# A change to a kernel

A Trainium2 kernel in Tile for eight cores. Each change is traced through the code before it is run; then its result is given, and at the end why.

## The inputs

From the reference program:

~~~python
D_MODEL = 1024
BATCH = 1
SEQ = 256
DEPTH = 2
N_MIXERS = 4
D_FF = 2816
BLOCK = 128
LN_EPS = 1e-5
RMS_EPS = 1e-6
NEG = -1e30
SWA_HEADS = 16
SWA_KV_HEADS = 4
SWA_HEAD_DIM = 64
SWA_WINDOW = 128
MLA_HEADS = 16
MLA_Q_LORA = 768
MLA_KV_LORA = 256
MLA_NOPE = 64
MLA_ROPE = 32
MLA_V = 64
ROPE_THETA = 10000.0
DSA_HEADS = 16
DSA_KV_HEADS = 4
DSA_HEAD_DIM = 64
IDX_HEADS = 8
IDX_DIM = 64
IDX_TOPK = 256
SB_HEADS = 16
SB_HEAD_DIM = 64
ALPHA = (2.0 * DEPTH) ** 0.25
BETA = (8.0 * DEPTH) ** -0.25
kernel_name = "interleaved_hybrid_swa_mla_dsa_stickbreak_macaron"
_drawn_inputs = setup_float32
def setup_float32(seed: int = 0) -> dict:
    key = jax.random.key(0)
    ks = iter(jax.random.split(key, 32))
    def dense(shape, fan_in, scale=1.0):
        return jax.random.normal(next(ks), shape, jnp.float32) * (scale * fan_in ** -0.5)
    def gain(shape):
        return 1.0 + 0.02 * jax.random.normal(next(ks), shape, jnp.float32)
    nA, nB, nC, nD = (_n_layers_of(m) for m in range(N_MIXERS))
    D = D_MODEL
    a_in = (SWA_HEADS + 2 * SWA_KV_HEADS) * SWA_HEAD_DIM
    b_in = MLA_Q_LORA + MLA_KV_LORA + MLA_ROPE
    c_in = (DSA_HEADS + 2 * DSA_KV_HEADS) * DSA_HEAD_DIM + IDX_HEADS * IDX_DIM + IDX_DIM + IDX_HEADS
    d_in = 3 * SB_HEADS * SB_HEAD_DIM
    return {
        "x": jax.random.normal(next(ks), (BATCH, SEQ, D), jnp.float32),
        "ffn1_w_gu": dense((DEPTH, D, 2 * D_FF), D),
        "ffn1_w_down": dense((DEPTH, D_FF, D), D_FF, BETA),
        "ffn2_w_gu": dense((DEPTH, D, 2 * D_FF), D),
        "ffn2_w_down": dense((DEPTH, D_FF, D), D_FF, BETA),
        "ln_g": gain((DEPTH, 3, D)),
        "ln_b": 0.02 * jax.random.normal(next(ks), (DEPTH, 3, D), jnp.float32),
        "a_w_in": dense((nA, D, a_in), D),
        "a_sinks": jax.random.normal(next(ks), (nA, SWA_HEADS), jnp.float32),
        "a_w_o": dense((nA, SWA_HEADS * SWA_HEAD_DIM, D), SWA_HEADS * SWA_HEAD_DIM, BETA),
        "b_w_in": dense((nB, D, b_in), D),
        "b_q_norm": gain((nB, MLA_Q_LORA)),
        "b_w_uq": dense((nB, MLA_Q_LORA, MLA_HEADS * (MLA_NOPE + MLA_ROPE)), MLA_Q_LORA),
        "b_kv_norm": gain((nB, MLA_KV_LORA)),
        "b_w_ukv": dense((nB, MLA_KV_LORA, MLA_HEADS * (MLA_NOPE + MLA_V)), MLA_KV_LORA),
        "b_w_o": dense((nB, MLA_HEADS * MLA_V, D), MLA_HEADS * MLA_V, BETA),
        "c_w_in": dense((nC, D, c_in), D),
        "c_w_o": dense((nC, DSA_HEADS * DSA_HEAD_DIM, D), DSA_HEADS * DSA_HEAD_DIM, BETA),
        "d_w_in": dense((nD, D, d_in), D),
        "d_w_o": dense((nD, SB_HEADS * SB_HEAD_DIM, D), SB_HEADS * SB_HEAD_DIM, BETA),
    }
def setup_float32(seed=0):
    import zlib
    import numpy as np
    out = dict(_drawn_inputs(seed))
    spreads = {}
    factors = {'a_sinks': 4.178, 'b_q_norm': 8.0, 'b_kv_norm': 8.0}
    for name, (base, spread) in spreads.items():
        noise = np.random.default_rng([zlib.crc32(name.encode()), seed]).standard_normal(out[name].shape)
        drawn = base * np.exp(spread * noise) if base else spread * noise
        out[name] = __import__('jax').numpy.asarray(drawn.astype(out[name].dtype))
    for name, factor in factors.items():
        out[name] = (out[name] * factor).astype(out[name].dtype)
    return out
def setup_inputs():
    return {k: jnp.asarray(v).astype(jnp.bfloat16) for k, v in setup_float32(0).items()}
~~~

## The kernel

This version passes the check below.

~~~python
import numpy as np
import concourse.bass as bass
from concourse import mybir
BF = mybir.dt.bfloat16
F32 = mybir.dt.float32
I32 = mybir.dt.int32
ALU = mybir.AluOpType
ACT = mybir.ActivationFunctionType
CORES = ("core_a", "core_b", "hbm")
ALPHA = (2.0 * 2) ** 0.25
LN_EPS = 1e-5
RMS_EPS = 1e-6
NEG = -1e30
FS = 352
KT = 8
def input_shard_spec():
    return {
        "ffn1_w_down": (None, CORES, None),
        "ffn2_w_down": (None, CORES, None),
        "a_sinks": (None, CORES),
        "a_w_o": (None, CORES, None),
        "b_w_uq": (None, None, CORES),
        "b_w_ukv": (None, None, CORES),
        "b_w_o": (None, CORES, None),
    }
def _tables():
    f = np.float32
    import ml_dtypes
    b16 = ml_dtypes.bfloat16
    slopes = np.array([2.0 ** (-8.0 * (i + 1) / 16) for i in range(16)], f)
    qi = np.arange(128)[:, None]
    kj = np.arange(256)[None, :]
    dist = qi + 128 - kj
    ok = (dist >= 0) & (dist < 128)
    bias = np.where(ok[None], -slopes[:, None, None] * dist[None].astype(f), f(NEG)).astype(f)
    bias = bias.reshape(8, 2, 128, 256).transpose(0, 2, 1, 3).copy()
    causal = np.where(dist >= 0, f(0), f(NEG)).astype(f)
    sel = np.zeros((8, 128, 16), f)
    for r in range(8):
        sel[r, 16 * r + np.arange(16), np.arange(16)] = 1
    mask = np.zeros((128, 2, 16), f)
    for p in range(128):
        mask[p, 0, p % 16] = 0.25
        mask[p, 1, p % 16] = 1.0
    bfc = np.concatenate([np.eye(128, dtype=f), mask.reshape(128, 32), np.zeros((128, 128), f)], 1)
    for i in range(32):
        bfc[i, 160 + 64 + i] = 1
        bfc[i, 160 + 96 + i] = 1
        bfc[32 + i, 160 + 64 + i] = 1
        bfc[32 + i, 160 + 96 + i] = 1
    pos = np.arange(256, dtype=f)
    inv = (10000.0 ** (-np.arange(0, 32, 2, dtype=f) / f(32))).astype(f)
    ang = pos[:, None] * inv[None]
    cos, sin = np.cos(ang).astype(f), np.sin(ang).astype(f)
    sc = f(96.0 ** -0.5)
    cs = np.full((128, 256), sc, f)
    cs[64:80] = cs[80:96] = cos.T * sc
    cs[96:112] = -sin.T * sc
    cs[112:128] = sin.T * sc
    kr = np.zeros((8, 32, 2, 2, 16), f)
    for r in range(8):
        for h in range(2):
            t = 128 * h + 16 * r + np.arange(16)
            kr[r, 0:16, 0, h] = kr[r, 16:32, 0, h] = cos[t].T
            kr[r, 0:16, 1, h] = -sin[t].T
            kr[r, 16:32, 1, h] = sin[t].T
    fc = np.concatenate([cs, causal], 1)
    return dict(bias=bias.reshape(8 * 128, 512), sel=sel.reshape(8 * 128, 16).astype(b16), bfc=bfc.astype(b16),
                fc=fc, kr=kr.reshape(8 * 32, 64))
def kernel(tc, ins, outs):
    nc = tc.nc
    out = outs[0]
    G = [list(range(8))]
    T = {k: nc.inline_tensor(v, name="tab_" + k) for k, v in _tables().items()}
    pid = nc.sync.partition_id()
    from contextlib import ExitStack
    with ExitStack() as es:
        wp = es.enter_context(tc.sbuf_pool(name="wts", bufs=1))
        ex = es.enter_context(tc.sbuf_pool(name="exch", bufs=1))
        wk = es.enter_context(tc.sbuf_pool(name="work", bufs=2))
        ps = es.enter_context(tc.psum_pool(name="ps", bufs=1))
        def pst(shape, tag, bufs, dt=F32):
            return ps.tile(shape, dt, tag=tag, name=tag, bufs=bufs)
        def wt(shape, name, dt=BF):
            return wp.tile(shape, dt, name=name)
        xs = wt([128, 2, 1024], "xs")
        bfc = wt([128, 288], "bfc")
        ident = bfc[:, 0:128]
        mask = [bfc[:, 128:144], bfc[:, 144:160]]
        emap = bfc[0:64, 160:288]
        selt = wt([128, 16], "selt")
        vecs = wt([104, 128], "vecs")
        gu = [wt([128, KT, 2, FS], f"gu{i}") for i in range(4)]
        dn = [wt([128, 3, 1024], f"dn{i}") for i in range(4)]
        aq = wt([128, KT, 128], "aq")
        ak = wt([128, KT, 2, 64], "ak")
        av = wt([128, KT, 64], "av")
        awo = wt([128, 1024], "awo")
        biasA = wt([128, 2, 256], "biasA", F32)
        sinkb = wt([128, 2], "sinkb")
        fc = wt([128, 512], "fc", F32)
        cs, causal = fc[:, 0:256], fc[:, 256:512]
        krt = wt([32, 2, 2, 16], "krt", F32)
        bw = wt([128, KT, 1088], "bw")
        uqs = wt([128, 6, 192], "uqs")
        ukvs = wt([128, 2, 256], "ukvs")
        bwo = wt([128, 1024], "bwo")
        gate = [None]
        def ld(o, i, eng=None):
            d = (eng or nc.sync).dma_start(out=o, in_=i)
            if gate[0] is not None:
                tc.add_manual_dep(d.ins, gate[0].ins.name, mybir.DependencyInfo(mybir.DependencyClass.Sync, mybir.DependencyReason.DATA), reason="paced load")
        def kp(ap):
            return ap.rearrange("(k p) f -> p k f", p=128)
        def gu_piece(i, c, n):
            l, src = i // 2, ins[("ffn1", "ffn2")[i % 2] + "_w_gu"]
            st = KT // n
            for g in range(2):
                ld(gu[i][:, c * st:(c + 1) * st, g, :], kp(src[l, c * st * 128:(c + 1) * st * 128, bass.ds(pid * FS + g * 8 * FS, FS)]))
        def dn_piece(i, m):
            l, src = i // 2, ins[("ffn1", "ffn2")[i % 2] + "_w_down"]
            M = 128 if m < 2 else 96
            ld(dn[i][0:M, m, :], src[l, 128 * m:128 * m + M, :])
        def L(f, *a):
            return lambda: f(*a)
        kvh = nc.sync.snap(pid // 2)
        aw = ins["a_w_in"]
        loads = {
            "aq": lambda: ld(aq[:], kp(aw[0, :, bass.ds(pid * 128, 128)])),
            "ak": lambda: ld(ak[:, :, 0, :], kp(aw[0, :, bass.ds(kvh * 64 + 1024, 64)])),
            "av": lambda: ld(av[:], kp(aw[0, :, bass.ds(kvh * 64 + 1280, 64)])),
            "awo": lambda: ld(awo[:], ins["a_w_o"][0, :, :]),
            "bias": lambda: ld(biasA[:].rearrange("p h k -> p (h k)"), T["bias"][bass.ds(pid * 128, 128), :]),
            "fc": lambda: ld(fc[:], T["fc"][:, :]),
            "krt": lambda: ld(krt[:].rearrange("p a b c -> p (a b c)"), T["kr"][bass.ds(pid * 32, 32), :]),
            "uq": lambda: ld(uqs[:], kp(ins["b_w_uq"][0, :, :])),
            "ukv": lambda: ld(ukvs[:], kp(ins["b_w_ukv"][0, :, :])),
            "bwo": lambda: ld(bwo[:], ins["b_w_o"][0, :, :]),
        }
        for k in range(KT):
            loads[f"bw{k}"] = L(lambda k: ld(bw[:, k, 0:1056], ins["b_w_in"][0, 128 * k:128 * k + 128, :]), k)
        for i in range(4):
            for c in range(4):
                loads[f"gu{i}.{c}"] = L(gu_piece, i, c, 4)
            for m in range(3):
                loads[f"dn{i}.{m}"] = L(dn_piece, i, m)
        rx2 = [[ex.tile([128, 1024], BF, name=f"rx{s}_{h}") for h in range(2)] for s in range(2)]
        rx = [rx2[s % 2] for s in range(6)]
        agA = [[ex.tile([128, 8, 8, 16], BF, name=f"ag{s}_{h}") for h in range(2)] for s in range(2)]
        agM = [ex.tile([128, 8, 11, 16], BF, name=f"agm_{h}") for h in range(2)]
        ag = [agA[0], agA[1], agA[0], agM, agA[1]]
        fin = [ex.tile([128, 1024], BF, name=f"fin{h}") for h in range(2)]
        pay = []
        for h in range(2):
            p = ex.tile([128, 11, 16], BF, name=f"pay{h}")
            nc.gpsimd.memset(p[:], 0.0)
            pay.append(p)
        ones = wt([128, 128], "ones")
        nc.gpsimd.memset(ones[:], 1.0)
        onesd = wt([128, 128], "onesd")
        nc.gpsimd.memset(onesd[:], 1.0 / 1024)
        alltiles = [t[:] for row in [*rx2, *agA, agM, fin] for t in row]
        cc = es.enter_context(tc.collective(replica_groups=G, shared_outs=alltiles, sems=24))
        sem_i = [0]
        def send(dst, src, **pat):
            s = cc.sems[sem_i[0]]
            sem_i[0] += 1
            inc = cc.remote_dma_broadcast_einops(dst[:], src[:], remote_sem=s, **pat)
            cc.wait_inc(s, inc, acquire=[dst[:]])
        for h in range(2):
            ld(xs[:, h, :], ins["x"][0, 128 * h:128 * h + 128, :])
        ld(bfc[:], T["bfc"][:, :], nc.scalar)
        gu_piece(0, 0, 4)
        ld(selt[:], T["sel"][bass.ds(pid * 128, 128), :])
        for c in range(1, 4):
            gu_piece(0, c, 4)
        for m in range(3):
            dn_piece(0, m)
        for k, lo, n in (("ln_g", 0, 48), ("ln_b", 48, 48), ("b_q_norm", 96, 6), ("b_kv_norm", 102, 2)):
            v = ins[k][:, :, :] if n == 48 else ins[k][:, :]
            ld(vecs[lo:lo + n, :], v.flatten().rearrange("(a p) -> a p", p=128), nc.scalar)
        ld(sinkb[:], ins["a_sinks"][0:1, :].broadcast_to([128, 2]), nc.scalar)
        vT = wt([128, 104], "vT", F32)
        nsink = wt([128, 2], "nsink", F32)
        uq = wt([128, 6, 2, 128], "uq")
        uqv = uqs[:].rearrange("p k (h f) -> p k h f", h=2)
        wkn = wt([128, 2, 2, 128], "wkn")
        ukv4 = ukvs[:].rearrange("p k (h f) -> p k h f", h=2)
        def prep_vecs():
            vps = pst([128, 104], "a", 1, BF)
            nc.tensor.transpose(vps[:], vecs[:], ident[0:104, 0:104])
            nc.scalar.copy(vT[:], vps[:])
            nc.gpsimd.tensor_scalar(nsink[:], sinkb[:], -1.0, None, ALU.mult)
        def prep_swa():
            nc.gpsimd.tensor_copy(ak[:, :, 1, :], ak[:, :, 0, :])
        def prep_mla():
            nc.gpsimd.memset(wkn[:], 0.0)
            nc.gpsimd.tensor_copy(bw[:, :, 1056:1072], bw[:, :, 1040:1056])
            nc.gpsimd.tensor_copy(bw[:, :, 1072:1088], bw[:, :, 1024:1040])
            nc.gpsimd.tensor_copy(wkn[:, :, :, 0:64], ukv4[:, :, :, 0:64])
            nc.gpsimd.tensor_copy(uq[:, :, :, 96:112], uqv[:, :, :, 80:96])
            nc.gpsimd.tensor_copy(uq[:, :, :, 112:128], uqv[:, :, :, 64:80])
            nc.gpsimd.tensor_copy(uq[:, :, :, 0:96], uqv)
        res = [None, None]
        xT = [wt([128, KT, 128], f"xT{h}") for h in range(2)]
        def prologue(h):
            tp = pst([128, KT, 128], "d", 2, BF)
            for k in range(KT):
                nc.tensor.transpose(tp[:, k, :], xs[:, h, 128 * k:128 * k + 128], ident)
            nc.vector.tensor_copy(xT[h][:, 0:4, :], tp[:, 0:4, :])
            nc.scalar.copy(xT[h][:, 4:8, :], tp[:, 4:8, :])
        def own_residual(h):
            rp = pst([128, KT, 16], "y", 1)
            for k in range(KT):
                nc.tensor.matmul(rp[:, k, :], lhsT=xs[:, h, 128 * k:128 * k + 128], rhs=selt[:], start=True, stop=True)
            r = wk.tile([128, KT, 16], F32, name=f"res{h}")
            nc.scalar.copy(r[:], rp[:])
            res[h] = r
        first = [None]
        def mm(*a, **k):
            i = nc.tensor.matmul(*a, **k)
            if first[0] is None:
                first[0] = i
            return i
        def partial_out(s, h, pd):
            sb = wk.tile([128, 1024], BF, name=f"part{h}", bufs=1)
            nc.scalar.copy(sb[:, 0:512], pd[0][:])
            nc.vector.tensor_copy(sb[:, 512:1024], pd[1][:])
            send(rx[s][h], sb, rearrange="R (S a) f -> S (R a) f")
        MS = [128, 128, 96]
        def act_tile(g, m):
            M = MS[m]
            th = wk.tile([128, 128], F32, name="th", bufs=3)
            nc.scalar.activation(th[0:M, :], g[0:M, 0, :], ACT.Tanh, scale=0.5)
            w = wk.tile([128, 128], F32, name="w", bufs=3)
            nc.vector.scalar_tensor_tensor(w[0:M, :], th[0:M, :], 1.0, g[0:M, 0, :], ALU.add, ALU.mult)
            ht = wk.tile([128, 128], BF, name="ht", bufs=6)
            nc.vector.tensor_tensor(ht[0:M, :], w[0:M, :], g[0:M, 1, :], ALU.mult)
            return ht
        def ffn(i, s, h, x, k_outer=False):
            hts = []
            if k_outer:
                gs = [pst([128, 2, 128], "g", 3) for _ in range(3)]
                for k in range(KT):
                    for m in range(3):
                        for e in range(2):
                            mm(gs[m][0:MS[m], e, :], lhsT=gu[i][:, k, e, 128 * m:128 * m + MS[m]], rhs=x(k), start=(k == 0 and e == 0), stop=(k == KT - 1 and e == 1))
                hts = [act_tile(gs[m], m) for m in range(3)]
                yield
            else:
                for m in range(3):
                    g = pst([128, 2, 128], "g", 3)
                    for e in range(2):
                        for k in range(KT):
                            mm(g[0:MS[m], e, :], lhsT=gu[i][:, k, e, 128 * m:128 * m + MS[m]], rhs=x(k), start=(k == 0), stop=(k == KT - 1))
                    hts.append(act_tile(g, m))
                    yield
            pd = [pst([128, 512], "d", 2) for _ in range(2)]
            for ms in ((0, 1), (2,)):
                for n in range(2):
                    for m in ms:
                        mm(pd[n][:], lhsT=hts[m][0:MS[m], :], rhs=dn[i][0:MS[m], m, 512 * n:512 * n + 512], start=(m == 0), stop=(m == 2))
            partial_out(s, h, pd)
            yield
        def rsqrt_half(hv, n):
            y = wk.tile([128, n], F32, name=f"nr_y{n}", bufs=6)
            nc.vector.tensor_scalar(y[:].bitcast(I32), hv[:].bitcast(I32), -0.5, float(0x5EF759DF), ALU.mult, ALU.add)
            for _ in range(2):
                a = wk.tile([128, n], F32, name=f"nr_a{n}", bufs=4)
                nc.vector.tensor_tensor(a[:], y[:], y[:], ALU.mult)
                b = wk.tile([128, n], F32, name=f"nr_b{n}", bufs=4)
                nc.vector.tensor_tensor(b[:], a[:], hv[:], ALU.mult)
                y2 = wk.tile([128, n], F32, name=f"nr_y{n}", bufs=6)
                nc.vector.scalar_tensor_tensor(y2[:], b[:], 1.5, y[:], ALU.subtract, ALU.mult)
                y = y2
            return y
        def reduce_partials(s, h, mk):
            yp = pst([128, KT, 16], "y", 1)
            for k in range(KT):
                mm(yp[:, k, :], lhsT=rx[s][h][:, 128 * k:128 * k + 128], rhs=mk, start=True, stop=True)
            y = wk.tile([128, KT, 16], F32, name="y")
            nc.vector.scalar_tensor_tensor(y[:], res[h][:], ALPHA, yp[:], ALU.mult, ALU.add)
            yy = wk.tile([128, KT, 2, 16], BF, name="yy")
            nc.scalar.copy(yy[:, :, 0, :], y[:])
            nc.vector.scalar_tensor_tensor(yy[:, :, 1, :], y[:], 0.5, y[:], ALU.mult, ALU.mult)
            return y, yy
        def normalize(h, y, yy, li):
            st = pst([128, 2, 16], "s", 1)
            for k in range(KT):
                mm(st[:], lhsT=onesd[:], rhs=yy[:, k, :, :], start=(k == 0), stop=(k == KT - 1))
            msq = wk.tile([128, 16], F32, name="msq")
            nc.scalar.activation(msq[:], st[:, 0, :], ACT.Square, scale=0.5 ** 0.5)
            cen = wk.tile([128, KT, 16], F32, name="cen")
            nc.vector.tensor_tensor(cen[:], y[:], st[:, 0:1, :].broadcast_to([128, KT, 16]), ALU.subtract)
            gv = vT[:, 8 * li:8 * li + 8].unsqueeze(2).broadcast_to([128, KT, 16])
            bv = vT[:, 48 + 8 * li:56 + 8 * li].unsqueeze(2).broadcast_to([128, KT, 16])
            cg = wk.tile([128, KT, 16], F32, name="cg")
            nc.gpsimd.tensor_tensor(cg[:], cen[:], gv, ALU.mult)
            hv = wk.tile([128, 16], F32, name="hv")
            nc.vector.scalar_tensor_tensor(hv[:], st[:, 1, :], 0.5 * LN_EPS, msq[:], ALU.add, ALU.subtract)
            rstd = rsqrt_half(hv, 16)
            xn = wk.tile([128, KT, 16], F32, name="xn")
            nc.vector.tensor_tensor(xn[:], cg[:], rstd[:].unsqueeze(1).broadcast_to([128, KT, 16]), ALU.mult)
            return xn, bv
        def norm_send(s, h, mk, li):
            y, yy = reduce_partials(s, h, mk)
            yield
            xn, bv = normalize(h, y, yy, li)
            xb = wk.tile([128, KT, 16], BF, name="xb")
            nc.vector.tensor_tensor(xb[:], xn[:], bv, ALU.add)
            send(ag[s][h], xb, repeat="R p k a -> S p R k a")
            r = wk.tile([128, KT, 16], F32, name=f"res{h}")
            nc.gpsimd.tensor_tensor(r[:], xn[:], bv, ALU.add)
            res[h] = r
            yield
        def norm_mla(s, h, mk, li):
            y, yy = reduce_partials(s, h, mk)
            yield
            xn, bv = normalize(h, y, yy, li)
            r = wk.tile([128, KT, 16], F32, name=f"res{h}")
            nc.vector.tensor_tensor(r[:], xn[:], bv, ALU.add)
            res[h] = r
            xo = wk.tile([128, KT, 2, 16], BF, name="xo")
            nc.vector.tensor_copy(xo[:, :, 0, :], r[:])
            nc.vector.tensor_tensor(xo[:, :, 1, :], r[:], xo[:, :, 0, :], ALU.subtract)
            yield
            cp = pst([128, 10, 2, 16], "a", 1)
            for t in range(10):
                c0, M = (128 * t, 128) if t < 8 else (1024 + 32 * (t - 8), 32)
                for k in range(KT):
                    mm(cp[0:M, t], lhsT=bw[:, k, c0:c0 + M], rhs=xo[:, k], start=(k == 0), stop=(k == KT - 1))
            cl = wk.tile([128, 10, 16], F32, name="cl")
            nc.scalar.copy(cl[:, 0:8], cp[:, 0:8, 1, :])
            nc.scalar.copy(cl[0:32, 8:10], cp[0:32, 8:10, 1, :])
            c = wk.tile([128, 10, 16], F32, name="c")
            nc.vector.tensor_tensor(c[:, 0:8], cl[:, 0:8], cp[:, 0:8, 0, :], ALU.add)
            sq = wk.tile([128, KT, 16], BF, name="sq")
            nc.vector.tensor_tensor(sq[:], c[:, 0:8], c[:, 0:8], ALU.mult)
            cgm = wk.tile([128, KT, 16], F32, name="cgm")
            nc.gpsimd.tensor_tensor(cgm[:], c[:, 0:8], vT[:, 96:104].unsqueeze(2).broadcast_to([128, KT, 16]), ALU.mult)
            nc.vector.tensor_tensor(c[0:32, 8:10], cl[0:32, 8:10], cp[0:32, 8:10, 0, :], ALU.add)
            yield
            sp = pst([128, 2, 16], "s", 1)
            for t in range(6):
                mm(sp[:, 0, :], lhsT=ones[:], rhs=sq[:, t, :], start=(t == 0), stop=(t == 5))
            for t in range(6, 8):
                mm(sp[:, 1, :], lhsT=ones[:], rhs=sq[:, t, :], start=(t == 6), stop=(t == 7))
            hr = wk.tile([128, 32], F32, name="hr")
            nc.vector.tensor_scalar(hr[:, 0:16], sp[:, 0, :], 0.5 / 768, 0.5 * RMS_EPS, ALU.mult, ALU.add)
            nc.vector.tensor_scalar(hr[:, 16:32], sp[:, 1, :], 0.5 / 256, 0.5 * RMS_EPS, ALU.mult, ALU.add)
            kr = wk.tile([32, 3, 16], F32, name="kr")
            nc.gpsimd.tensor_tensor(kr[:, 0:2], c[0:32, 8:10], krt[:, :, h, :], ALU.mult)
            nc.gpsimd.tensor_tensor(kr[:, 2], kr[:, 0], kr[:, 1], ALU.add)
            nc.gpsimd.tensor_copy(pay[h][0:32, 10, :], kr[:, 2])
            klo = wk.tile([32, 16], F32, name="klo")
            nc.gpsimd.tensor_tensor(klo[:], kr[:, 2], pay[h][0:32, 10, :], ALU.subtract)
            nc.gpsimd.tensor_copy(pay[h][32:64, 10, :], klo[:])
            rr = rsqrt_half(hr, 32)
            ckf = wk.tile([128, 2, 16], F32, name="ckf")
            nc.vector.tensor_tensor(ckf[:], cgm[:, 6:8], rr[:, 16:32].unsqueeze(1).broadcast_to([128, 2, 16]), ALU.mult)
            nc.scalar.copy(pay[h][:, 6:8], ckf[:])
            nc.vector.tensor_tensor(pay[h][:, 0:6], cgm[:, 0:6], rr[:, 0:16].unsqueeze(1).broadcast_to([128, 6, 16]), ALU.mult)
            nc.vector.tensor_tensor(pay[h][:, 8:10], ckf[:], pay[h][:, 6:8], ALU.subtract)
            send(ag[s][h], pay[h], repeat="R p k a -> S p R k a")
            yield
        def softmax_pv(h, S, bias, init, V, wo, s, sink):
            nk = h + 1
            P = wk.tile([128, 2, 256], BF, name="P")
            for hd in range(2):
                sb = wk.tile([128, 256], F32, name="sb", bufs=4)
                nm = wk.tile([128, 1], F32, name="nm", bufs=4)
                nc.vector.tensor_tensor_reduce(sb[:, 0:128 * nk], S[hd][:, 0:128 * nk], bias(hd), -1.0, init(hd), ALU.add, ALU.min, nm[:])
                sm = wk.tile([128, 1], F32, name="sm", bufs=4)
                pu = wk.tile([128, 256], BF, name="pu", bufs=4)
                nc.scalar.activation(pu[:, 0:128 * nk], sb[:, 0:128 * nk], ACT.Exp, bias=nm[:], scale=-1.0, accum_out=sm[:])
                if sink:
                    se = wk.tile([128, 1], F32, name="se", bufs=4)
                    nc.scalar.activation(se[:], nsink[:, hd:hd + 1], ACT.Exp, bias=nm[:], scale=-1.0)
                    nc.vector.tensor_tensor(sm[:], sm[:], se[:], ALU.add)
                rc = wk.tile([128, 1], F32, name="rc", bufs=4)
                nc.vector.reciprocal(rc[:], sm[:])
                nc.vector.tensor_scalar(P[:, hd, 0:128 * nk], pu[:, 0:128 * nk], rc[:], None, ALU.mult)
            yield
            pt = pst([128, 2, nk, 128], "a", 1, BF)
            pts = wk.tile([128, 2, 2, 128], BF, name="pts")
            for hd in range(2):
                for kb in range(nk):
                    nc.tensor.transpose(pt[:, hd, kb, :], P[:, hd, 128 * kb:128 * kb + 128], ident)
            nc.vector.tensor_copy(pts[:, 0, 0:nk, :], pt[:, 0])
            nc.scalar.copy(pts[:, 1, 0:nk, :], pt[:, 1])
            yield
            op = pst([128, 128], "g", 3)
            for hd in range(2):
                for kb in range(nk):
                    mm(op[64 * hd:64 * hd + 64, :], lhsT=V(kb, hd), rhs=pts[:, hd, kb, :], start=(kb == 0), stop=(kb == nk - 1))
            oT = wk.tile([128, 128], BF, name="oT")
            nc.scalar.copy(oT[:], op[:])
            yield
            pd = [pst([128, 512], "d", 2) for _ in range(2)]
            for n in range(2):
                mm(pd[n][:], lhsT=oT[:], rhs=wo[:, 512 * n:512 * n + 512], start=True, stop=True)
            partial_out(s, h, pd)
            yield
        kTa = wt([128, 256], "kTa")
        Va = wt([128, 2, 64], "Va")
        def swa(s, h, x):
            qk = pst([128, 2, 128], "g", 3)
            for e, w in ((0, aq), (1, ak)):
                for k in range(KT):
                    lw = w[:, k, :] if e == 0 else w[:, k, :, :].rearrange("p d f -> p (d f)")
                    mm(qk[:, e, :], lhsT=lw, rhs=x(k), start=(k == 0), stop=(k == KT - 1))
            qT = wk.tile([128, 128], BF, name="qT")
            nc.scalar.mul(qT[:], qk[:, 0, :], 0.125)
            nc.vector.tensor_copy(kTa[:, 128 * h:128 * h + 128], qk[:, 1, :])
            vtp = pst([64, 128], "a", 1)
            for k in range(KT):
                mm(vtp[:], lhsT=av[:, k, :], rhs=x(k), start=(k == 0), stop=(k == KT - 1))
            vts = wk.tile([64, 128], BF, name="vts")
            nc.scalar.copy(vts[:], vtp[:])
            yield
            nk = h + 1
            S = []
            for hd in range(2):
                sp = pst([128, 256], "g", 3)
                mm(sp[:, 0:128 * nk], lhsT=qT[64 * hd:64 * hd + 64, :], rhs=kTa[64 * hd:64 * hd + 64, 0:128 * nk], start=True, stop=True)
                S.append(sp)
            vp = pst([128, 64], "a", 1, BF)
            nc.tensor.transpose(vp[:], vts[:], ident[0:64, 0:64])
            nc.scalar.copy(Va[:, h, :], vp[:])
            off = 128 * (1 - h)
            yield from softmax_pv(h, S, lambda hd: biasA[:, hd, off:256], lambda hd: nsink[:, hd:hd + 1], lambda kb, hd: Va[:, kb, :], awo, s, True)
        kTb = wt([128, 2, 256], "kTb", F32)
        Vb = wt([128, 2, 128], "Vb")
        def mla(s, h):
            e = ag[s - 1][h]
            kp_ = pst([128, 2, 128], "g", 3)
            for hd in range(2):
                for t in range(4):
                    mm(kp_[:, hd, :], lhsT=wkn[:, t % 2, hd, :], rhs=e[:, :, 6 + t, :], start=(t == 0), stop=False)
                mm(kp_[:, hd, :], lhsT=emap, rhs=e[0:64, :, 10, :], start=False, stop=True)
            nc.scalar.copy(kTb[:, :, 128 * h:128 * h + 128], kp_[:])
            ckv = wk.tile([128, 2, 8, 16], BF, name="ckv")
            for t in range(2):
                nc.vector.tensor_copy(ckv[:, t], e[:, :, 6 + t, :])
            qp = pst([128, 2, 128], "g", 3)
            for hd in range(2):
                for t in range(6):
                    mm(qp[:, hd, :], lhsT=uq[:, t, hd, :], rhs=e[:, :, t, :], start=(t == 0), stop=(t == 5))
            qT = wk.tile([128, 2, 128], F32, name="qTb")
            nc.vector.tensor_tensor(qT[:], qp[:], cs[:, 128 * h:128 * h + 128].unsqueeze(1).broadcast_to([128, 2, 128]), ALU.mult)
            vp = pst([128, 128], "a", 1)
            for t in range(2):
                mm(vp[:], lhsT=ckv[:, t].rearrange("p r a -> p (r a)"), rhs=ukv4[:, t, :, 64:128], start=(t == 0), stop=(t == 1))
            nc.scalar.copy(Vb[:, h, :], vp[:])
            yield
            nk = h + 1
            S = []
            for hd in range(2):
                sp = pst([128, 256], "g", 3)
                mm(sp[:, 0:128 * nk], lhsT=qT[:, hd, :], rhs=kTb[:, hd, 0:128 * nk], start=True, stop=True)
                S.append(sp)
            off = 128 * (1 - h)
            yield from softmax_pv(h, S, lambda hd: causal[:, off:256], lambda hd: 3.0e38, lambda kb, hd: Vb[:, kb, 64 * hd:64 * hd + 64], bwo, s, False)
        def norm_out(s, h, mk, li):
            y, yy = reduce_partials(s, h, mk)
            yield
            xn, bv = normalize(h, y, yy, li)
            xb = wk.tile([128, KT, 16], BF, name="xb")
            nc.vector.tensor_tensor(xb[:], xn[:], bv, ALU.add)
            yield
            fp = pst([16, 1024], "a", 1, BF)
            for k in range(KT):
                nc.tensor.transpose(fp[:, 128 * k:128 * k + 128], xb[:, k, :], ident)
            fo = wk.tile([16, 1024], BF, name="fo")
            nc.vector.tensor_copy(fo[:, 0:512], fp[:, 0:512])
            nc.scalar.copy(fo[:, 512:1024], fp[:, 512:1024])
            send(fin[h], fo, repeat="R a f -> S (R a) f")
            nc.sync.dma_start(out=out[0, 128 * h:128 * h + 128, :], in_=fin[h][:])
            yield
        def program(h):
            x = [lambda k: xT[h][:, k, :]] + [(lambda k, s=s: ag[s][h][:, :, k, :]) for s in range(5)]
            yield from ffn(0, 0, h, x[0], k_outer=(h == 0))
            yield from norm_send(0, h, mask[0], 0)
            yield from swa(1, h, x[1])
            yield from norm_send(1, h, mask[1], 1)
            yield from ffn(1, 2, h, x[2])
            yield from norm_send(2, h, mask[0], 2)
            yield from ffn(2, 3, h, x[3])
            yield from norm_mla(3, h, mask[0], 3)
            yield from mla(4, h)
            yield from norm_send(4, h, mask[1], 4)
            yield from ffn(3, 5, h, x[5])
            yield from norm_out(5, h, mask[0], 5)
        plan = """
        A:GU0  B:F0 A:D
        B:F1 A:R aq ak av prep_swa
        B:F2 A:S
        B:D awo bias
        A:Q gu1.0 gu1.1
        B:R gu1.2 gu1.3
        A:SC B:S dn1.0
        A:PT A:PV A:WO
        B:Q dn1.1 dn1.2 gu2.0
        A:R gu2.1 gu2.2
        B:SC A:S gu2.3
        B:PT B:PV B:WO
        A:F0 B:R dn2.0 dn2.1 dn2.2
        A:F1 B:S A:F2 A:D
        B:F0 A:R bw0 bw1 bw2 bw3
        B:F1 A:S B:F2 B:D
        A:F0 B:R bw4 bw5 bw6 bw7
        A:F1 B:S A:F2 A:D
        B:F0 A:R uq ukv fc krt prep_mla
        B:F1 A:S B:F2 A:C B:D A:C2 bwo
        A:KQ gu3.0 gu3.1
        B:R A:SC B:S A:PT A:PV A:WO B:C gu3.2 gu3.3
        B:C2 A:R dn3.0 dn3.1 dn3.2
        A:S B:KQ B:SC A:F0 B:PT B:PV B:WO A:F1 A:F2
        B:R A:D B:S
        B:F0 A:R B:F1 A:S B:F2 A:O B:D B:R B:S B:O
        """
        progs = {"A": program(0), "B": program(1)}
        preps = {"prep_swa": prep_swa, "prep_mla": prep_mla}
        ET = mybir.EngineType
        with tc.manual_schedule(engines={ET.PE, ET.SP}):
            prologue(0)
            prologue(1)
            own_residual(0)
            own_residual(1)
            prep_vecs()
            for w in plan.split():
                if ":" in w:
                    first[0] = None
                    next(progs[w[0]])
                    if first[0] is not None:
                        gate[0] = first[0]
                elif w in preps:
                    preps[w]()
                else:
                    loads[w]()
            for p in progs.values():
                assert next(p, "end") == "end"
~~~

## The check

Each version is built for the chip and then run in the instruction-level simulator with its race detector on. The run must end, and the outputs must be finite and agree with the reference within bounds. A version can fail by a data race, a semaphore race, a deadlock, NaN or inf, wrong values, a read of memory that it has not written, or a refusal by the build. The simulator fills memory that was never written with NaN and refuses most reads of bytes that still belong to an earlier tile. Tile gives a tile its slot at its first write; tiles of one tag take their slots in the order in which the code first writes them, while other ready work may be reordered; a deadlock over slots is found when the kernel is built.

## Change 1, to the kernel above

~~~diff
--- before.py
+++ after.py
@@ -155,10 +155,15 @@
             p = ex.tile([128, 11, 16], BF, name=f"pay{h}")
             nc.gpsimd.memset(p[:], 0.0)
             pay.append(p)
+        onesd = wt([128, 128], "onesd")
+        nc.gpsimd.memset(onesd[:], 1.0 / 1024)
+        warm = wt([128, 512], "warm")
+        nc.vector.memset(warm[:], 0.0)
         ones = wt([128, 128], "ones")
         nc.gpsimd.memset(ones[:], 1.0)
-        onesd = wt([128, 128], "onesd")
-        nc.gpsimd.memset(onesd[:], 1.0 / 1024)
+        mhalf = wt([128, 32], "mhalf", F32)
+        nc.gpsimd.memset(mhalf[:], -0.5)
+        alphaI = wt([128, 128], "alphaI", F32)
         alltiles = [t[:] for row in [*rx2, *agA, agM, fin] for t in row]
         cc = es.enter_context(tc.collective(replica_groups=G, shared_outs=alltiles, sems=24))
         sem_i = [0]
@@ -176,18 +181,19 @@
             gu_piece(0, c, 4)
         for m in range(3):
             dn_piece(0, m)
-        for k, lo, n in (("ln_g", 0, 48), ("ln_b", 48, 48), ("b_q_norm", 96, 6), ("b_kv_norm", 102, 2)):
-            v = ins[k][:, :, :] if n == 48 else ins[k][:, :]
-            ld(vecs[lo:lo + n, :], v.flatten().rearrange("(a p) -> a p", p=128), nc.scalar)
-        ld(sinkb[:], ins["a_sinks"][0:1, :].broadcast_to([128, 2]), nc.scalar)
         vT = wt([128, 104], "vT", F32)
         nsink = wt([128, 2], "nsink", F32)
         uq = wt([128, 6, 2, 128], "uq")
         uqv = uqs[:].rearrange("p k (h f) -> p k h f", h=2)
         wkn = wt([128, 2, 2, 128], "wkn")
         ukv4 = ukvs[:].rearrange("p k (h f) -> p k h f", h=2)
+        def load_vecs():
+            for k, lo, n in (("ln_g", 0, 48), ("ln_b", 48, 48), ("b_q_norm", 96, 6), ("b_kv_norm", 102, 2)):
+                v = ins[k][:, :, :] if n == 48 else ins[k][:, :]
+                ld(vecs[lo:lo + n, :], v.flatten().rearrange("(a p) -> a p", p=128))
+            ld(sinkb[:], ins["a_sinks"][0:1, :].broadcast_to([128, 2]))
         def prep_vecs():
-            vps = pst([128, 104], "a", 1, BF)
+            vps = pst([128, 104], "g", 4, BF)
             nc.tensor.transpose(vps[:], vecs[:], ident[0:104, 0:104])
             nc.scalar.copy(vT[:], vps[:])
             nc.gpsimd.tensor_scalar(nsink[:], sinkb[:], -1.0, None, ALU.mult)
@@ -210,7 +216,7 @@
             nc.vector.tensor_copy(xT[h][:, 0:4, :], tp[:, 0:4, :])
             nc.scalar.copy(xT[h][:, 4:8, :], tp[:, 4:8, :])
         def own_residual(h):
-            rp = pst([128, KT, 16], "y", 1)
+            rp = pst([128, KT, 16], "y", 2)
             for k in range(KT):
                 nc.tensor.matmul(rp[:, k, :], lhsT=xs[:, h, 128 * k:128 * k + 128], rhs=selt[:], start=True, stop=True)
             r = wk.tile([128, KT, 16], F32, name=f"res{h}")
@@ -224,36 +230,46 @@
             return i
         def partial_out(s, h, pd):
             sb = wk.tile([128, 1024], BF, name=f"part{h}", bufs=1)
-            nc.scalar.copy(sb[:, 0:512], pd[0][:])
-            nc.vector.tensor_copy(sb[:, 512:1024], pd[1][:])
+            for n in range(2):
+                nc.vector.tensor_copy(sb[:, 512 * n:512 * n + 240], pd[n][:, 0:240])
+                nc.scalar.copy(sb[:, 512 * n + 240:512 * n + 512], pd[n][:, 240:512])
+            residual(h)
             send(rx[s][h], sb, rearrange="R (S a) f -> S (R a) f")
         MS = [128, 128, 96]
-        def act_tile(g, m):
+        def act_gate(g, m):
             M = MS[m]
             th = wk.tile([128, 128], F32, name="th", bufs=3)
-            nc.scalar.activation(th[0:M, :], g[0:M, 0, :], ACT.Tanh, scale=0.5)
+            nc.scalar.activation(th[0:M, :], g, ACT.Tanh, scale=0.5)
             w = wk.tile([128, 128], F32, name="w", bufs=3)
-            nc.vector.scalar_tensor_tensor(w[0:M, :], th[0:M, :], 1.0, g[0:M, 0, :], ALU.add, ALU.mult)
+            nc.vector.scalar_tensor_tensor(w[0:M, :], th[0:M, :], 1.0, g, ALU.add, ALU.mult)
+            return w
+        def act_up(w, u, m):
             ht = wk.tile([128, 128], BF, name="ht", bufs=6)
-            nc.vector.tensor_tensor(ht[0:M, :], w[0:M, :], g[0:M, 1, :], ALU.mult)
+            nc.vector.tensor_tensor(ht[0:MS[m], :], w[0:MS[m], :], u, ALU.mult)
             return ht
         def ffn(i, s, h, x, k_outer=False):
             hts = []
+            def wgu(k, e, m):
+                return gu[i][:, k, e, 128 * m:128 * m + MS[m]]
             if k_outer:
-                gs = [pst([128, 2, 128], "g", 3) for _ in range(3)]
+                gs = [pst([128, 2, 128], "g", 4) for _ in range(3)]
                 for k in range(KT):
                     for m in range(3):
                         for e in range(2):
-                            mm(gs[m][0:MS[m], e, :], lhsT=gu[i][:, k, e, 128 * m:128 * m + MS[m]], rhs=x(k), start=(k == 0 and e == 0), stop=(k == KT - 1 and e == 1))
-                hts = [act_tile(gs[m], m) for m in range(3)]
+                            mm(gs[m][0:MS[m], e, :], lhsT=wgu(k, e, m), rhs=x(k), start=(k == 0 and e == 0), stop=(k == KT - 1 and e == 1))
+                for m in range(3):
+                    w = act_gate(gs[m][0:MS[m], 0, :], m)
+                    hts.append(act_up(w, gs[m][0:MS[m], 1, :], m))
                 yield
             else:
                 for m in range(3):
-                    g = pst([128, 2, 128], "g", 3)
-                    for e in range(2):
-                        for k in range(KT):
-                            mm(g[0:MS[m], e, :], lhsT=gu[i][:, k, e, 128 * m:128 * m + MS[m]], rhs=x(k), start=(k == 0), stop=(k == KT - 1))
-                    hts.append(act_tile(g, m))
+                    g, u = [pst([128, 128], "g", 4) for _ in range(2)]
+                    for k in range(KT):
+                        mm(g[0:MS[m], :], lhsT=wgu(k, 0, m), rhs=x(k), start=(k == 0), stop=(k == KT - 1))
+                    w = act_gate(g[0:MS[m], :], m)
+                    for k in range(KT):
+                        mm(u[0:MS[m], :], lhsT=wgu(k, 1, m), rhs=x(k), start=(k == 0), stop=(k == KT - 1))
+                    hts.append(act_up(w, u[0:MS[m], :], m))
                     yield
             pd = [pst([128, 512], "d", 2) for _ in range(2)]
             for ms in ((0, 1), (2,)):
@@ -262,50 +278,46 @@
                         mm(pd[n][:], lhsT=hts[m][0:MS[m], :], rhs=dn[i][0:MS[m], m, 512 * n:512 * n + 512], start=(m == 0), stop=(m == 2))
             partial_out(s, h, pd)
             yield
-        def rsqrt_half(hv, n):
-            y = wk.tile([128, n], F32, name=f"nr_y{n}", bufs=6)
-            nc.vector.tensor_scalar(y[:].bitcast(I32), hv[:].bitcast(I32), -0.5, float(0x5EF759DF), ALU.mult, ALU.add)
-            for _ in range(2):
-                a = wk.tile([128, n], F32, name=f"nr_a{n}", bufs=4)
-                nc.vector.tensor_tensor(a[:], y[:], y[:], ALU.mult)
-                b = wk.tile([128, n], F32, name=f"nr_b{n}", bufs=4)
-                nc.vector.tensor_tensor(b[:], a[:], hv[:], ALU.mult)
-                y2 = wk.tile([128, n], F32, name=f"nr_y{n}", bufs=6)
-                nc.vector.scalar_tensor_tensor(y2[:], b[:], 1.5, y[:], ALU.subtract, ALU.mult)
-                y = y2
-            return y
+        def rsqrt(v, n):
+            r = wk.tile([128, n], F32, name=f"rs{n}", bufs=4)
+            nc.gpsimd.tensor_tensor(r[:], v[:], mhalf[:, 0:n], ALU.pow)
+            return r
+        ypt = [None, None]
+        def residual(h):
+            ypt[h] = pst([128, 10, 16], "y", 2)[:]
+            mm(ypt[h][:, 0:KT, :].rearrange("p k a -> p (k a)"), lhsT=alphaI[:], rhs=res[h][:].rearrange("p k a -> p (k a)"), start=True, stop=False, skip_group_check=True)
         def reduce_partials(s, h, mk):
-            yp = pst([128, KT, 16], "y", 1)
+            yp = ypt[h]
             for k in range(KT):
-                mm(yp[:, k, :], lhsT=rx[s][h][:, 128 * k:128 * k + 128], rhs=mk, start=True, stop=True)
-            y = wk.tile([128, KT, 16], F32, name="y")
-            nc.vector.scalar_tensor_tensor(y[:], res[h][:], ALPHA, yp[:], ALU.mult, ALU.add)
+                mm(yp[:, k, :], lhsT=rx[s][h][:, 128 * k:128 * k + 128], rhs=mk, start=False, stop=(k == KT - 1), skip_group_check=True)
             yy = wk.tile([128, KT, 2, 16], BF, name="yy")
-            nc.scalar.copy(yy[:, :, 0, :], y[:])
-            nc.vector.scalar_tensor_tensor(yy[:, :, 1, :], y[:], 0.5, y[:], ALU.mult, ALU.mult)
-            return y, yy
-        def normalize(h, y, yy, li):
-            st = pst([128, 2, 16], "s", 1)
+            nc.vector.tensor_copy(yy[:, :, 0, :], yp[:, 0:KT, :])
+            nc.scalar.activation(yy[:, :, 1, :], yp[:, 0:KT, :], ACT.Square)
+            return yp, yy
+        def normalize(h, yp, yy, li):
+            st = yp[:, KT:KT + 2, :]
             for k in range(KT):
-                mm(st[:], lhsT=onesd[:], rhs=yy[:, k, :, :], start=(k == 0), stop=(k == KT - 1))
+                mm(st, lhsT=onesd[:], rhs=yy[:, k, :, :], start=(k == 0), stop=(k == KT - 1))
             msq = wk.tile([128, 16], F32, name="msq")
-            nc.scalar.activation(msq[:], st[:, 0, :], ACT.Square, scale=0.5 ** 0.5)
+            nc.scalar.activation(msq[:], st[:, 0, :], ACT.Square)
+            mu = wk.tile([128, 1, 16], F32, name="mu")
+            nc.scalar.copy(mu[:, 0, :], st[:, 0, :])
+            v = wk.tile([128, 16], F32, name="v")
+            nc.vector.scalar_tensor_tensor(v[:], st[:, 1, :], LN_EPS, msq[:], ALU.add, ALU.subtract)
+            rstd = rsqrt(v, 16)
             cen = wk.tile([128, KT, 16], F32, name="cen")
-            nc.vector.tensor_tensor(cen[:], y[:], st[:, 0:1, :].broadcast_to([128, KT, 16]), ALU.subtract)
+            nc.vector.tensor_tensor(cen[:], yp[:, 0:KT, :], mu[:].broadcast_to([128, KT, 16]), ALU.subtract)
             gv = vT[:, 8 * li:8 * li + 8].unsqueeze(2).broadcast_to([128, KT, 16])
             bv = vT[:, 48 + 8 * li:56 + 8 * li].unsqueeze(2).broadcast_to([128, KT, 16])
             cg = wk.tile([128, KT, 16], F32, name="cg")
-            nc.gpsimd.tensor_tensor(cg[:], cen[:], gv, ALU.mult)
-            hv = wk.tile([128, 16], F32, name="hv")
-            nc.vector.scalar_tensor_tensor(hv[:], st[:, 1, :], 0.5 * LN_EPS, msq[:], ALU.add, ALU.subtract)
-            rstd = rsqrt_half(hv, 16)
+            nc.vector.tensor_tensor(cg[:], cen[:], gv, ALU.mult)
             xn = wk.tile([128, KT, 16], F32, name="xn")
             nc.vector.tensor_tensor(xn[:], cg[:], rstd[:].unsqueeze(1).broadcast_to([128, KT, 16]), ALU.mult)
             return xn, bv
         def norm_send(s, h, mk, li):
-            y, yy = reduce_partials(s, h, mk)
-            yield
-            xn, bv = normalize(h, y, yy, li)
+            yp, yy = reduce_partials(s, h, mk)
+            yield
+            xn, bv = normalize(h, yp, yy, li)
             xb = wk.tile([128, KT, 16], BF, name="xb")
             nc.vector.tensor_tensor(xb[:], xn[:], bv, ALU.add)
             send(ag[s][h], xb, repeat="R p k a -> S p R k a")
@@ -314,9 +326,9 @@
             res[h] = r
             yield
         def norm_mla(s, h, mk, li):
-            y, yy = reduce_partials(s, h, mk)
-            yield
-            xn, bv = normalize(h, y, yy, li)
+            yp, yy = reduce_partials(s, h, mk)
+            yield
+            xn, bv = normalize(h, yp, yy, li)
             r = wk.tile([128, KT, 16], F32, name=f"res{h}")
             nc.vector.tensor_tensor(r[:], xn[:], bv, ALU.add)
             res[h] = r
@@ -324,7 +336,7 @@
             nc.vector.tensor_copy(xo[:, :, 0, :], r[:])
             nc.vector.tensor_tensor(xo[:, :, 1, :], r[:], xo[:, :, 0, :], ALU.subtract)
             yield
-            cp = pst([128, 10, 2, 16], "a", 1)
+            cp = pst([128, 10, 2, 16], "g", 4)
             for t in range(10):
                 c0, M = (128 * t, 128) if t < 8 else (1024 + 32 * (t - 8), 32)
                 for k in range(KT):
@@ -340,14 +352,14 @@
             nc.gpsimd.tensor_tensor(cgm[:], c[:, 0:8], vT[:, 96:104].unsqueeze(2).broadcast_to([128, KT, 16]), ALU.mult)
             nc.vector.tensor_tensor(c[0:32, 8:10], cl[0:32, 8:10], cp[0:32, 8:10, 0, :], ALU.add)
             yield
-            sp = pst([128, 2, 16], "s", 1)
+            sp = pst([128, 2, 16], "g", 4)
             for t in range(6):
                 mm(sp[:, 0, :], lhsT=ones[:], rhs=sq[:, t, :], start=(t == 0), stop=(t == 5))
             for t in range(6, 8):
                 mm(sp[:, 1, :], lhsT=ones[:], rhs=sq[:, t, :], start=(t == 6), stop=(t == 7))
             hr = wk.tile([128, 32], F32, name="hr")
-            nc.vector.tensor_scalar(hr[:, 0:16], sp[:, 0, :], 0.5 / 768, 0.5 * RMS_EPS, ALU.mult, ALU.add)
-            nc.vector.tensor_scalar(hr[:, 16:32], sp[:, 1, :], 0.5 / 256, 0.5 * RMS_EPS, ALU.mult, ALU.add)
+            nc.vector.tensor_scalar(hr[:, 0:16], sp[:, 0, :], 1.0 / 768, RMS_EPS, ALU.mult, ALU.add)
+            nc.vector.tensor_scalar(hr[:, 16:32], sp[:, 1, :], 1.0 / 256, RMS_EPS, ALU.mult, ALU.add)
             kr = wk.tile([32, 3, 16], F32, name="kr")
             nc.gpsimd.tensor_tensor(kr[:, 0:2], c[0:32, 8:10], krt[:, :, h, :], ALU.mult)
             nc.gpsimd.tensor_tensor(kr[:, 2], kr[:, 0], kr[:, 1], ALU.add)
@@ -355,7 +367,7 @@
             klo = wk.tile([32, 16], F32, name="klo")
             nc.gpsimd.tensor_tensor(klo[:], kr[:, 2], pay[h][0:32, 10, :], ALU.subtract)
             nc.gpsimd.tensor_copy(pay[h][32:64, 10, :], klo[:])
-            rr = rsqrt_half(hr, 32)
+            rr = rsqrt(hr, 32)
             ckf = wk.tile([128, 2, 16], F32, name="ckf")
             nc.vector.tensor_tensor(ckf[:], cgm[:, 6:8], rr[:, 16:32].unsqueeze(1).broadcast_to([128, 2, 16]), ALU.mult)
             nc.scalar.copy(pay[h][:, 6:8], ckf[:])
@@ -381,7 +393,7 @@
                 nc.vector.reciprocal(rc[:], sm[:])
                 nc.vector.tensor_scalar(P[:, hd, 0:128 * nk], pu[:, 0:128 * nk], rc[:], None, ALU.mult)
             yield
-            pt = pst([128, 2, nk, 128], "a", 1, BF)
+            pt = pst([128, 2, nk, 128], "g", 4, BF)
             pts = wk.tile([128, 2, 2, 128], BF, name="pts")
             for hd in range(2):
                 for kb in range(nk):
@@ -389,7 +401,7 @@
             nc.vector.tensor_copy(pts[:, 0, 0:nk, :], pt[:, 0])
             nc.scalar.copy(pts[:, 1, 0:nk, :], pt[:, 1])
             yield
-            op = pst([128, 128], "g", 3)
+            op = pst([128, 128], "g", 4)
             for hd in range(2):
                 for kb in range(nk):
                     mm(op[64 * hd:64 * hd + 64, :], lhsT=V(kb, hd), rhs=pts[:, hd, kb, :], start=(kb == 0), stop=(kb == nk - 1))
@@ -404,7 +416,7 @@
         kTa = wt([128, 256], "kTa")
         Va = wt([128, 2, 64], "Va")
         def swa(s, h, x):
-            qk = pst([128, 2, 128], "g", 3)
+            qk = pst([128, 2, 128], "g", 4)
             for e, w in ((0, aq), (1, ak)):
                 for k in range(KT):
                     lw = w[:, k, :] if e == 0 else w[:, k, :, :].rearrange("p d f -> p (d f)")
@@ -412,7 +424,7 @@
             qT = wk.tile([128, 128], BF, name="qT")
             nc.scalar.mul(qT[:], qk[:, 0, :], 0.125)
             nc.vector.tensor_copy(kTa[:, 128 * h:128 * h + 128], qk[:, 1, :])
-            vtp = pst([64, 128], "a", 1)
+            vtp = pst([64, 128], "g", 4)
             for k in range(KT):
                 mm(vtp[:], lhsT=av[:, k, :], rhs=x(k), start=(k == 0), stop=(k == KT - 1))
             vts = wk.tile([64, 128], BF, name="vts")
@@ -421,10 +433,10 @@
             nk = h + 1
             S = []
             for hd in range(2):
-                sp = pst([128, 256], "g", 3)
+                sp = pst([128, 256], "g", 4)
                 mm(sp[:, 0:128 * nk], lhsT=qT[64 * hd:64 * hd + 64, :], rhs=kTa[64 * hd:64 * hd + 64, 0:128 * nk], start=True, stop=True)
                 S.append(sp)
-            vp = pst([128, 64], "a", 1, BF)
+            vp = pst([128, 64], "g", 4, BF)
             nc.tensor.transpose(vp[:], vts[:], ident[0:64, 0:64])
             nc.scalar.copy(Va[:, h, :], vp[:])
             off = 128 * (1 - h)
@@ -433,7 +445,7 @@
         Vb = wt([128, 2, 128], "Vb")
         def mla(s, h):
             e = ag[s - 1][h]
-            kp_ = pst([128, 2, 128], "g", 3)
+            kp_ = pst([128, 2, 128], "g", 4)
             for hd in range(2):
                 for t in range(4):
                     mm(kp_[:, hd, :], lhsT=wkn[:, t % 2, hd, :], rhs=e[:, :, 6 + t, :], start=(t == 0), stop=False)
@@ -442,13 +454,13 @@
             ckv = wk.tile([128, 2, 8, 16], BF, name="ckv")
             for t in range(2):
                 nc.vector.tensor_copy(ckv[:, t], e[:, :, 6 + t, :])
-            qp = pst([128, 2, 128], "g", 3)
+            qp = pst([128, 2, 128], "g", 4)
             for hd in range(2):
                 for t in range(6):
                     mm(qp[:, hd, :], lhsT=uq[:, t, hd, :], rhs=e[:, :, t, :], start=(t == 0), stop=(t == 5))
             qT = wk.tile([128, 2, 128], F32, name="qTb")
             nc.vector.tensor_tensor(qT[:], qp[:], cs[:, 128 * h:128 * h + 128].unsqueeze(1).broadcast_to([128, 2, 128]), ALU.mult)
-            vp = pst([128, 128], "a", 1)
+            vp = pst([128, 128], "g", 4)
             for t in range(2):
                 mm(vp[:], lhsT=ckv[:, t].rearrange("p r a -> p (r a)"), rhs=ukv4[:, t, :, 64:128], start=(t == 0), stop=(t == 1))
             nc.scalar.copy(Vb[:, h, :], vp[:])
@@ -456,19 +468,19 @@
             nk = h + 1
             S = []
             for hd in range(2):
-                sp = pst([128, 256], "g", 3)
+                sp = pst([128, 256], "g", 4)
                 mm(sp[:, 0:128 * nk], lhsT=qT[:, hd, :], rhs=kTb[:, hd, 0:128 * nk], start=True, stop=True)
                 S.append(sp)
             off = 128 * (1 - h)
             yield from softmax_pv(h, S, lambda hd: causal[:, off:256], lambda hd: 3.0e38, lambda kb, hd: Vb[:, kb, 64 * hd:64 * hd + 64], bwo, s, False)
         def norm_out(s, h, mk, li):
-            y, yy = reduce_partials(s, h, mk)
-            yield
-            xn, bv = normalize(h, y, yy, li)
+            yp, yy = reduce_partials(s, h, mk)
+            yield
+            xn, bv = normalize(h, yp, yy, li)
             xb = wk.tile([128, KT, 16], BF, name="xb")
             nc.vector.tensor_tensor(xb[:], xn[:], bv, ALU.add)
             yield
-            fp = pst([16, 1024], "a", 1, BF)
+            fp = pst([16, 1024], "g", 4, BF)
             for k in range(KT):
                 nc.tensor.transpose(fp[:, 128 * k:128 * k + 128], xb[:, k, :], ident)
             fo = wk.tile([16, 1024], BF, name="fo")
@@ -492,9 +504,8 @@
             yield from ffn(3, 5, h, x[5])
             yield from norm_out(5, h, mask[0], 5)
         plan = """
-        A:GU0  B:F0 A:D
-        B:F1 A:R aq ak av prep_swa
-        B:F2 A:S
+        A:GU0 prep_vecs B:F0 A:D
+        B:F1 B:F2 A:R aq ak av prep_swa A:S
         B:D awo bias
         A:Q gu1.0 gu1.1
         B:R gu1.2 gu1.3
@@ -520,14 +531,18 @@
         B:F0 A:R B:F1 A:S B:F2 A:O B:D B:R B:S B:O
         """
         progs = {"A": program(0), "B": program(1)}
-        preps = {"prep_swa": prep_swa, "prep_mla": prep_mla}
+        preps = {"prep_vecs": prep_vecs, "prep_swa": prep_swa, "prep_mla": prep_mla}
         ET = mybir.EngineType
         with tc.manual_schedule(engines={ET.PE, ET.SP}):
+            wu = pst([128, 512], "g", 4)
+            for _ in range(14):
+                nc.tensor.matmul(wu[:], lhsT=onesd[:], rhs=warm[:], start=True, stop=True)
             prologue(0)
             prologue(1)
             own_residual(0)
             own_residual(1)
-            prep_vecs()
+            load_vecs()
+            nc.vector.tensor_scalar(alphaI[:], ident, ALPHA, None, ALU.mult)
             for w in plan.split():
                 if ":" in w:
                     first[0] = None
~~~

### Trace

1. Hunks in order.
 - Setup: `onesd` moves up; new `warm` (bf16, 1024 B), `mhalf` (F32, 128 B), `alphaI` (F32, 512 B).
 - The vector and sink loads become `load_vecs`, on `nc.sync` instead of `nc.scalar`.
 - `prep_vecs` uses tag "g" and becomes a plan word after A:GU0.
 - `own_residual` uses "y" with 2 slots.
 - `partial_out` has four split copies and calls `residual(h)`.
 - `act_tile` becomes `act_gate`/`act_up`; later FFNs use two PSUM tiles per m.
 - `rsqrt_half` becomes a GpSimd `pow`; the 0.5 factors go.
 - `residual`/`reduce_partials`/`normalize`: ALPHA*res is accumulated in PSUM, with `st` in columns 128 to 159 of the same tile.
 - Every "a" and "s" tile moves to "g", 4 slots.
 - Plan: B:F2 before A:R. Prelude: 14 warm matmuls, `load_vecs`, and `alphaI` filled.

2. PSUM budget. Remaining tags are "g" 4, "d" 2, "y" 2, which is 8 banks of 8. The largest "g" tiles are `wu` [128,512] F32 = 2048 B and `fp` [16,1024] bf16 = 2048 B; `cp` is 10*2*16*4 = 1280 B. The "y" tile is 10*16*4 = 640 B. No user of "a" or "s" is left: vps, cp, pt, vtp, both vp, fp, `st` and the MLA sp are all rewritten. Each tile fits one bank.

3. New names and first reads.
 - `warm` and `onesd` are memset before the warm matmuls.
 - `mhalf` is memset whole, and `mhalf[:, 0:n]` takes n = 16 or 32 of its 32 columns.
 - `alphaI` has no memset, but `nc.vector.tensor_scalar(alphaI[:], ident, ALPHA, ...)` writes all 128 columns before the plan loop. Its first reader is the residual matmul in A:D. `ident` comes from the `bfc` load.
 - `wu` is written and never read, which holds its slot only until its matmuls end.

4. Does `prep_vecs` read `vecs` before the loads? `load_vecs()` is traced before the plan, and rows 0–47, 48–95, 96–101, 102–103 cover all 104. `gate[0]` is None then. `vT` is first read in A:S and `nsink` in A:SC, both after the plan's prep_vecs. The transpose waits on the DMAs as a tracked dependency.

5. Accumulation in "y". `residual` issues one matmul with `start=True` over columns 0 to 127 (k, a flattened), 128 partitions. The Trainium skill's PSUM page says this clears the bank's written bits, overwrites, and sets the bits of the columns written. `reduce_partials` then issues k = 0, 3, 7 into columns 0–15, 48–63, 112–127 with `start=False`: each adds. Can another `start=True` hit that bank in between? Each live tile has its own bank, and the other half's steps use another "y" tile. The sum is ALPHA*res + partial, as before.

6. `st = yp[:, KT:KT + 2, :]` starts with `start=(k == 0)` in the same bank, clearing the bits of columns 0–127. No further add goes to those columns, and the clear leaves data intact, so `cen` still reads y. The old `cp` loop already did likewise: t = 1's start clears t = 0's bits, and t = 0 is read later. A region with no `stop` of its own (k = 0 to 6) resembles `gs` with e = 0, which is read with its stop only on e = 1. The numerical order is right: `st` depends on `yy`, which depends on all eight adds.

7. Is there a bank conflict between engines in `normalize` or `partial_out`? `yy` is filled by VectorE and ScalarE from one bank; `pd[n]` is split 0:240 and 240:512 between the same two. Tile serialises two engines on one bank within a tensor, and the prologue already splits one bank `tp` this way. The four copies cover 0–239, 240–511, 512–751, 752–1023: all of `sb` is written before the send.

8. Operand rules. `cen` takes PSUM `yp` with SBUF `mu`; `v` takes PSUM `st` with SBUF `msq`; the gate product takes `th` in SBUF with `g` in PSUM; `act_up` takes `w` with `u`. Each has one PSUM input, as VectorE allows. GpSimd's `pow` reads `v`/`hr` and `mhalf`, all SBUF, and `cg` left GpSimd for VectorE. The Trainium skill does not say whether `pow` is accepted there; this is the residual doubt. The fp32 matmul with `alphaI` and `res` has fp32 on both sides, like `qT` with `kTb`.

9. Values. `yy` slot 1 is y² instead of 0.5y²; `st` times 1/1024 gives E[y²]; v = E[y²] + eps − mu², power −0.5. The RMS factors become 1/768 and 1/256 with full RMS_EPS. Both drop the 0.5 that `rsqrt_half` needed. `ones` and `onesd` keep their roles, and mask 0.25 still meets (tanh+1)*g*u.

10. Can the "y" slots deadlock? Two `own_residual` tiles free after ScalarE copies. Later allocations in plan order: A:D, B:D, A:WO, B:WO, A:D, B:D, A:D, B:D, A:WO, B:WO, A:D, B:D. Middle case "B:R A:D B:S": the A:S before it was two lines up in the stream, so only B's tile is live and A's slot frees. The last B:D follows B's S. At most two are live, and PE never waits on a reader that needs a later PE instruction.

11. The same question for "g". GU0 holds three, prep_vecs a fourth; B:F0's g and u wait for readers that need only earlier PE work. Per FFN m: g written, gate read, u written, then `act_up` needs g's and u's finished matmuls. SC uses S0, S1, vp; KQ uses kp_, qp, vp. All readers sit in the same step, none across a yield. `ht` with 6 slots holds at most 3 of A and 3 of B; in the new first lines A's three end at A:D before B:F1.

12. `res[h]` at `residual`: S (or `norm_mla`) sets it before the next D or WO of that half, and `own_residual` before the first. It is the same tile the old `reduce_partials` read. The A:R gate's first matmul is now a mask matmul, still after the received `rx`, so the loads aq, ak, av wait as before.

13. Exchange reuse: `rx2[s % 2]` is rewritten at s+2 only after peers get `ag[s]`, and that send still depends on `yy`, hence on the mask matmuls that read rx[s]. The chain survives the removal of `y`. Two DMAs moved off ScalarE bring no ordering that others relied on.

14. SBUF grows by about 1.7 KB in `wts`, while the `y` and `nr_*` tiles leave `work`; a rough sum of about 180 KiB stays far under the limit.

15. Weighing. No fault was found. The riskiest access is `cen`'s read of `yp[:, 0:KT, :]` after `st` starts a group in its bank; the closing line is `mm(st, ..., start=(k == 0), ...)`, issued only after every add and clearing bits, not data. What remains is the builder's acceptance of `pow` on GpSimd, and the skipped group check. The forecast is that it passes.

Verdict before the run: it passes the check (chance of passing: 82 in 100).

### Result

The version passed the check.

## Why change 1 passed

A near version deadlocked:

~~~text
concourse.bass_interp.DeadlockException: Deadlock detected!
Tile y_1882 (needed by I-1883, InstMatmult from kernel.py::227) is waiting for a slot of tag 'y' (without tag= or offset=, a tile's tag is its name) of pool 'ps' (bufs=1); all of that tag's slots are held by y_1806.
If the tiles on a line above must be live at the same time, raise bufs= for their tag or give some of them another tag.
Core 0, ins I-1887, InstMatmult from kernel.py::227 deadlocked waiting for instruction I-1883, InstMatmult from kernel.py::227 to start in instruction I-1887
[cut]
~~~

From that version to this one (the hunks that bear on the fault; one other is left out):

~~~diff
--- before.py
+++ after.py
@@ -217,5 +217,5 @@
             nc.scalar.copy(xT[h][:, 4:8, :], tp[:, 4:8, :])
         def own_residual(h):
-            rp = pst([128, KT, 16], "y", 1)
+            rp = pst([128, KT, 16], "y", 2)
             for k in range(KT):
                 nc.tensor.matmul(rp[:, k, :], lhsT=xs[:, h, 128 * k:128 * k + 128], rhs=selt[:], start=True, stop=True)
@@ -285,6 +285,6 @@
         ypt = [None, None]
         def residual(h):
-            ypt[h] = pst([128, KT, 16], "y", 1)
-            mm(ypt[h][:].rearrange("p k a -> p (k a)"), lhsT=alphaI[:], rhs=res[h][:].rearrange("p k a -> p (k a)"), start=True, stop=False, skip_group_check=True)
+            ypt[h] = pst([128, 10, 16], "y", 2)[:]
+            mm(ypt[h][:, 0:KT, :].rearrange("p k a -> p (k a)"), lhsT=alphaI[:], rhs=res[h][:].rearrange("p k a -> p (k a)"), start=True, stop=False, skip_group_check=True)
         def reduce_partials(s, h, mk):
             yp = ypt[h]
@@ -292,11 +292,11 @@
                 mm(yp[:, k, :], lhsT=rx[s][h][:, 128 * k:128 * k + 128], rhs=mk, start=False, stop=(k == KT - 1), skip_group_check=True)
             yy = wk.tile([128, KT, 2, 16], BF, name="yy")
-            nc.vector.tensor_copy(yy[:, :, 0, :], yp[:])
-            nc.scalar.activation(yy[:, :, 1, :], yp[:], ACT.Square)
+            nc.vector.tensor_copy(yy[:, :, 0, :], yp[:, 0:KT, :])
+            nc.scalar.activation(yy[:, :, 1, :], yp[:, 0:KT, :], ACT.Square)
             return yp, yy
         def normalize(h, yp, yy, li):
-            st = pst([128, 2, 16], "s", 1)
+            st = yp[:, KT:KT + 2, :]
             for k in range(KT):
-                mm(st[:], lhsT=onesd[:], rhs=yy[:, k, :, :], start=(k == 0), stop=(k == KT - 1))
+                mm(st, lhsT=onesd[:], rhs=yy[:, k, :, :], start=(k == 0), stop=(k == KT - 1))
             msq = wk.tile([128, 16], F32, name="msq")
             nc.scalar.activation(msq[:], st[:, 0, :], ACT.Square)
@@ -353,5 +353,5 @@
             nc.vector.tensor_tensor(c[0:32, 8:10], cl[0:32, 8:10], cp[0:32, 8:10, 0, :], ALU.add)
             yield
-            sp = pst([128, 2, 16], "s", 1)
+            sp = pst([128, 2, 16], "g", 4)
             for t in range(6):
                 mm(sp[:, 0, :], lhsT=ones[:], rhs=sq[:, t, :], start=(t == 0), stop=(t == 5))
@@ -535,5 +535,5 @@
         ET = mybir.EngineType
         with tc.manual_schedule(engines={ET.PE, ET.SP}):
-            wu = pst([128, 512], "s", 1)
+            wu = pst([128, 512], "g", 4)
             for _ in range(14):
                 nc.tensor.matmul(wu[:], lhsT=onesd[:], rhs=warm[:], start=True, stop=True)
~~~

The code decides this case: `residual(h)` allocates a "y" tile in each D or WO step, and that tile stays live until `cen` reads `yp[:, 0:KT, :]` in the same half's S step.

Two such tiles are live at once in one place in the plan: `B:R A:D B:S`. B's tile comes from B:WO on the line above and ends at B:S, and A:D allocates A's in between. PE follows the written order, so A's residual matmul precedes B's `st` matmuls. B's `cen` needs `mu`, which comes from those `st` matmuls.

With `"y", 1` that is a cycle. A's matmul waits for B's slot, and B's release waits for a later matmul. The message fits: a matmul needing y_1882 waits while y_1806 holds the only slot, and a matmul, I-1887, waits for I-1883. The message does not name the steps, but the plan has no other place with two live "y" tiles, so these are A:D's and B:S's.

`ypt[h] = pst([128, 10, 16], "y", 2)[:]` breaks the cycle. Its bank comes from dropping tag "s": g 4, d 2, y 1, s 1 were already 8 banks. `st` moves into columns 128 to 159 of the "y" tile, and `sp` and `wu` move to "g". The `start=True` of `st` clears written bits, not data (PSUM page), so the later `cen` read holds.

The trace in hindsight. Step 10 decided it: it found `B:R A:D B:S` and counted at most two live "y" tiles, which matches the two slots.

One detail there is false: "the A:S before it was two lines up in the stream". That A:S opens the line directly above, `A:S B:KQ B:SC ...`; the conclusion stands. Step 12 says the gate's first matmul "is now a mask matmul"; the old `reduce_partials` also began with a matmul on `mk`, so nothing changed there. Step 13's "Two DMAs moved off ScalarE" is a miscount: `load_vecs` moves five, four for `vecs` and one for `sinkb`; its conclusion does not depend on the number. Step 1's "Every "a" and "s" tile moves to "g"" is false for `st` of `normalize`, which moves into the "y" tile, as the line before it in that step says.

The pass settles for the checker the doubts of steps 8 and 15: `pow` on GpSimd and the skipped group check were accepted. Their behaviour on a chip is not run. Step 14's 180 KiB was a rough sum, not formed in bytes. Step 15 ranked the `st` read as riskiest, while the near run failed on slots.

To carry over. When a PSUM tile's first write moves earlier, into another step of an interleaved plan, walk the plan and count the tiles of its tag live between first write and last reader. If that reader depends on an instruction that the same engine issues only after the next such tile's first write, and `manual_schedule` holds that engine to the written order, the tag needs a slot for each live tile, or some of them another tag, or the plan another order.
